# A change to a kernel

A Trainium2 kernel in raw Bass. Each change is traced through the code before it is run; then its result is given, and at the end why.

## The inputs

From the reference program:

~~~python
D_MODEL = 1024
BATCH = 1
SEQ = 512
DEPTH = 1
HEAD_DIM = 64
ATTN_WIDTH = D_MODEL // 2
N_ATTN_HEADS = ATTN_WIDTH // HEAD_DIM
N_KV_HEADS = 2
KV_WIDTH = N_KV_HEADS * HEAD_DIM
WINDOW = 128
BLOCK = 128
ROPE_THETA = 500000.0
ROTARY_DIM = HEAD_DIM // 4
POOL_WINDOWS = (2, 4, 8, 16)
N_POOL_GROUPS = len(POOL_WINDOWS)
POOL_WIDTH = D_MODEL // 2
POOL_GROUP_WIDTH = POOL_WIDTH // N_POOL_GROUPS
MIX_WIDTH = ATTN_WIDTH + POOL_WIDTH
IN_WIDTH = ATTN_WIDTH + 2 * KV_WIDTH + POOL_WIDTH
D_FF = 2816
EPS = 1e-6
DEPTH_2 = 2
CHUNK = 64
ROPE_THETA_2 = 10000.0
A_Q_HEADS = (D_MODEL // 2) // HEAD_DIM
A_KV_HEADS = A_Q_HEADS // 4
A_WINDOW = 128
A_PREV_CHUNKS = A_WINDOW // CHUNK
B_KEY_DIM = 128
B_VAL_DIM = 128
B_HEADS = (D_MODEL // 2) // B_VAL_DIM
B_BLOCK = 32
C_HEADS = D_MODEL // HEAD_DIM
C_PREV_CHUNKS = 8
REL_CLIP = 128
CONV_WIDTH = 3
A_Q_DIM = A_Q_HEADS * HEAD_DIM
A_KV_DIM = A_KV_HEADS * HEAD_DIM
B_QK_DIM = B_HEADS * B_KEY_DIM
B_V_DIM = B_HEADS * B_VAL_DIM
def setup_inputs(seed=0):
    out = dict(first_inputs(seed))
    for name, value in second_inputs(seed + 1).items():
        if name != "x":
            out[name + "_2"] = value
    return out
def setup_inputs(seed=0):
    import zlib
    import numpy as np
    out = dict(_drawn_inputs(seed))
    spreads = {}
    factors = {'sink_logits': 64.0, 'even_sinks_2': 64.0, 'hgrn_norm_w_2': 7.749, 'ffn_conv_b_2': 3.335}
    for name, (base, spread) in spreads.items():
        noise = np.random.default_rng([zlib.crc32(name.encode()), seed]).standard_normal(out[name].shape)
        drawn = base * np.exp(spread * noise) if base else spread * noise
        out[name] = jnp.asarray(drawn.astype(out[name].dtype))
    for name, factor in factors.items():
        out[name] = (out[name] * factor).astype(out[name].dtype)
    return out
~~~

## The kernel

This version passes the check below. Parts that the changes do not touch are left out, as marked.

~~~python
import concourse.bass as bass
import numpy as np
from concourse import mybir
from contextlib import ExitStack
F32 = mybir.dt.float32
F32R = mybir.dt.float32r
U32 = mybir.dt.uint32
ALU = mybir.AluOpType
ACT = mybir.ActivationFunctionType
P = 128
T = 512
D = 1024
KD = D // P
F = 2816
KF = F // P
NB = T // P
# ... lines 17 to 19 left out
PAIR = 2 * KD * P
# ... lines 21 to 36 left out
NVEC = _c
# ... lines 38 to 50 stand in the diff
PAIR_TILES = []
for _s in STAGES:
    _s.q0, _s.g0 = _q, _g
# ... lines 54 to 57 left out
BY = {s.name: s for s in STAGES}
for _n, _x, _r in (("up1", 0, 0), ("in1", 1, 1), ("up2", 2, 2), ("in2", 3, 4), ("up3", 4, 6), ("in3", 5, 8), ("up4", 6, 10)):
    BY[_n].x_index, BY[_n].stat = _x, _r
# ... lines 61 to 63 left out
    BY[_n].x_index, BY[_n].stat, BY[_n].next_norm, BY[_n].factor = _x, _r, (COL[_v] if _v else None), _f
NW = COL["norm_w_2"]
BARRIERS = {
    "down2": dict(kind="final", col=COL["final_norm"], next_col=NW + 0 * KD, x_index=3, stat=4, h0=0),
    "out2": dict(kind="post", col=NW + 1 * KD, next_col=NW + 2 * KD, x_index=4, stat=6, h0=8),
    "down3": dict(kind="post", col=NW + 3 * KD, next_col=NW + 4 * KD, x_index=5, stat=8, h0=16),
    "out3": dict(kind="post", col=NW + 5 * KD, next_col=NW + 6 * KD, x_index=6, stat=10, h0=24),
# ... lines 71 to 80 stand in the diff
    for _h in range(_a["heads"]):
        for _n in range(NB):
# ... lines 83 to 88 left out
def chunk(t, m, width=T):
    if isinstance(m, int):
        return t[:, m * width:(m + 1) * width]
    return t[:, bass.ds(m * width, width)]
def column(t, c):
    return t[:, c:c + 1] if isinstance(c, int) else t[:, bass.ds(c, 1)]
def repeat(eng, n, body, first=0, last=0):
    first = min(first, n)
    last = min(last, n - first)
# ... lines 98 to 107 left out
def build(nc, x_t, vecs, weights, mixer_consts, pool_tab, small_consts, pool_w, sinks, rel_bias, out_t, scratch, skew, stop=None):
    names = [s.name for s in STAGES]
    stages = STAGES if stop is None else STAGES[:names.index(stop) + 1]
    last_pair = stages[-1].q0 + stages[-1].pairs
# ... lines 112 to 118 stand in the diff
            t = at(name, [P, words], dt, place[0])
            place[0] += (words * 4 + 31) // 32 * 32
            return t
        def sem(name):
            return ctx.enter_context(nc.semaphore(name))
        act_at = place[0]
        act = new("act", 2 * KF * T, F32R)
        x_at = place[0]
        x_split = new("x_split", 2 * KD * T, F32R)
        h = new("h", KD * T)
        raw = new("raw", 2 * PAIR)
        w_hi = new("w_hi", 2 * PAIR, F32R)
        w_lo = new("w_lo", 2 * PAIR, F32R)
# ... lines 132 to 137 left out
        ssum = new("ssum", T)
        rstd = new("rstd", T)
# ... lines 140 to 143 left out
        arena_words = (place[0] - base + 3) // 4
# ... lines 145 to 151 stand in the diff
        mask = mconst[:, 2 * T:2 * T + 384]
        perm = mconst[:, 2 * T + 384:3 * T]
        pick = [mconst[:, 3 * T + g * P:3 * T + (g + 1) * P] for g in range(2)]
# ... lines 155 to 170 stand in the diff
        csum = up_at("csum", T + 1 + 2 * PAD, 19)
        pool_e = up_at("pool_e", T + 1, 21)
        hf, hq, hg, hv = (proj[:, k * T:(k + 4) * T] for k in (0, 4, 8, 12))
        he, hk, hc = up_at("he", 4 * T, 28), up_at("hk", 4 * T, 32), up_at("hc", 4 * T, 40)
# ... lines 175 to 185 stand in the diff
        hi_rounded = sem("hi_rounded")
        lo_rounded = sem("lo_rounded")
        pair_done = sem("pair_done")
        evacuated = sem("evacuated")
# ... lines 190 to 198 left out
        x_ready = sem("x_ready")
# ... lines 200 to 205 left out
        rstd_ready = sem("rstd_ready")
# ... lines 207 to 213 left out
        const_landed = sem("const_landed")
        tab_landed = sem("tab_landed")
        sink_landed = sem("sink_landed")
        rope_ps = sem("rope_ps")
        rope_done = sem("rope_done")
        kdup_done = sem("kdup_done")
        v_ps = sem("v_ps")
        v_done = sem("v_done")
        scores_ps = sem("scores_ps")
        neg_max = sem("neg_max")
# ... lines 224 to 227 left out
        weighed = sem("weighed")
        far_ready = sem("far_ready")
        csum_done = sem("csum_done")
        csum_used = sem("csum_used")
# ... lines 232 to 237 stand in the diff
        hg_sig = sem("hg_sig")
# ... lines 239 to 261 left out
        NEG, ROW, INV = (tiny[:, 16 * k:16 * (k + 1)] for k in range(3))
# ... lines 263 to 318 stand in the diff
                u = step - LAG_T
                if 0 <= u < len(units):
                    nk = units[u][4]
                    pe.wait_ge(probs_normed, u0 + u + 1)
# ... lines 323 to 329 stand in the diff
                    c, hh, n, lo, nk = units[u]
# ... lines 331 to 350 stand in the diff
                for g in range(4):
                    pe.wait_ge(pool_diff, g + 1)
                    pe.matmul(bank(4 + g), pw[:, g * P:(g + 1) * P], pool_d[g][:, :], start=True, stop=True).then_inc(pool_ps, 1)
# ... lines 354 to 365 stand in the diff
                    eng.wait_ge(probs_t_ps, u0 + u + 1)
                    if u >= 2:
                        eng.wait_ge(weighed, u0 + u - 1)
                    w = units[u][4] * P
                    eng.activation(prob_t[:, (u % 2) * T:(u % 2) * T + w], bank(3 + u % 2)[:, 0:w], ACT.Copy).then_inc(probs_t, 1)
# ... lines 371 to 389 stand in the diff
                    eng.activation(chunk(mix_hi, 4 + g), bank(4 + g), ACT.Copy, scale=column(vec, COL["pool_scale"] + g))\
                        .then_inc(mix_hi_ready, 1)
        def attention_dve(eng, a, link):
            at_, units = ATTENTIONS[a], ATTENTIONS[a]["units"]
            u0, nc_ = at_["u0"], at_["heads"] // 2
            eng.wait_ge(evacuated, projected(a))
            eng.wait_ge(const_landed, 16 * (a + 1))
# ... lines 397 to 401 left out
            def rotated(out, plain, turned, done, count):
                link(eng.tensor_tensor(rot_a[:, :], plain, cos, ALU.mult))
                link(eng.tensor_tensor(rot_b[:, :], turned, sin, ALU.mult))
                eng.tensor_tensor(out, rot_a[:, :], rot_b[:, :], ALU.add).then_inc(done, 1)
                eng.wait_ge(done, count)
            def rotate(c):
                eng.wait_ge(rope_ps, 6 * a + 2 + c + 1)
                rotated(chunk(proj, at_["q"] + c), chunk(proj, at_["q"] + c), bank(7), rope_done, 4 * a + c + 1)
            def window_sums(g):
                if g:
                    eng.wait_ge(csum_used, g)
# ... lines 413 to 423 stand in the diff
                    c, hh, n, lo, nk = units[u]
# ... lines 425 to 431 stand in the diff
                    k = stat_col(c, hh, n)
# ... lines 433 to 446 stand in the diff
                    eng.wait_ge(mix_hi_ready, KD * a + c + 1)
# ... lines 448 to 454 stand in the diff
            if a == 0:
                for g in range(4):
                    eng.wait_ge(mix_hi_ready, 4 + g + 1)
                    eng.scalar_tensor_tensor(chunk(mix_lo, 4 + g), bank(4 + g), column(vec, COL["pool_scale"] + g),
                                             chunk(mix_hi, 4 + g).bitcast(F32), ALU.mult, ALU.subtract).then_inc(mix_ready, 1)
        def pool_gpsimd(eng):
            for g, w in enumerate(POOL_WINDOWS):
# ... lines 462 to 467 left out
                eng.tensor_tensor(pool_e[:, :], pool_e[:, :], ptab[:, g * TAIL:g * TAIL + T + 1], ALU.mult).then_inc(pool_step, 1)
                eng.wait_ge(pool_step, 2 * g + 1)
                eng.tensor_tensor(pool_d[g][:, :], pool_e[:, 0:T], pool_e[:, 1:T + 1], ALU.add).then_inc(pool_step, 1)
                eng.wait_ge(pool_step, 2 * g + 2)
                eng.tensor_tensor(pool_d[g][:, :], pool_d[g][:, :], chunk(proj, 6 + g), ALU.subtract).then_inc(pool_diff, 1)
        def skewed(hd):
# ... lines 474 to 492 stand in the diff
            for hd in range(4):
                for n in range(NB):
                    ins = pe.transpose(bank(4 + hd)[:, n * P:(n + 1) * P], src[:, hd * T + n * P:hd * T + (n + 1) * P], ident)
                ins.then_inc(hg_tp, 1)
        def hgrn_pe(pe):
            pe.wait_ge(mix_ready, KD + 4)
            pe.wait_ge(hg_q, 3)
            def mean_square(hd):
                pe.wait_ge(hg_osq, hd + 1)
                for n in range(NB):
                    ins = pe.matmul(bank(7)[:, n:n + 1], osq[:, n * P:(n + 1) * P], mean_head[:, 0:1], start=True, stop=True)
# ... lines 504 to 571 left out
            def split(hd):
                eng.wait_ge(hg_norm, hd + 1)
                eng.activation(chunk(mix_hi, 4 + hd), up[:, :], ACT.Copy).then_inc(mix_hi_ready, 1)
# ... lines 575 to 719 left out
        def _(pe):
# ... lines 721 to 725 left out
            def mean_squares(r):
                pe.wait_ge(vec_landed, 32)
                pe.wait_ge(ssum_ready, KD * (r + 1))
                for n in range(NB):
                    ins = pe.matmul(bank(STATS_BANK)[:, n:n + 1], ssum[:, n * P:(n + 1) * P], mean_d[:, 0:1], start=True, stop=True)
                ins.then_inc(ms_ready, 1)
            def spread_roots(r):
                pe.wait_ge(diag_ready, r + 1)
                pe.matmul(bank(STATS_BANK), mean_d, rstd[:, :], start=True, stop=True).then_inc(spread, 1)
            def product(b, hi, lo, rhs_hi, rhs_lo, start, stop):
                pe.matmul(bank(b), hi, rhs_hi, start=start, stop=False)
                pe.matmul(bank(b), hi, rhs_lo, start=False, stop=False)
# ... lines 738 to 752 stand in the diff
                    stats_at = 2 if st.name in ("up1", "in1", "up2") else 4
                    def body(i, u=2, st=st, r_hi=r_hi, r_lo=r_lo, ready=ready, mixed=mixed, stats_at=stats_at):
                        for s in range(u):
                            slot, pair_bank = (st.q0 + s) % 2, (st.g0 + s) % 2
                            wait(pe, lo_rounded, st.q0 + s + 1 + 2 * i)
                            wait(pe, evacuated, st.g0 + s - 1 + 2 * i)
# ... lines 759 to 811 left out
        def round_weights(eng, q, i, per):
            slot = q % 2
            wait(eng, raw_landed[slot], 16 * (q // 2 + 1) + 8 * per * i)
            wait(eng, pair_done, q - 1 + per * i)
            n = PAIR_TILES[q] * P
            w = slice(slot * PAIR, slot * PAIR + n)
            eng.activation(w_hi[:, w], raw[:, w], ACT.Copy).then_inc(hi_rounded, 1)
        def rest_weights(eng, q, i, per):
            slot = q % 2
            wait(eng, hi_rounded, q + 1 + per * i)
            n = PAIR_TILES[q] * P
            w = slice(slot * PAIR, slot * PAIR + n)
            eng.tensor_tensor(w_lo[:, w], raw[:, w], w_hi[:, w].bitcast(F32), ALU.subtract).then_inc(lo_rounded, 1)
        def square(eng, r, m, src, parity):
            wait_act(eng, ssum_ready, KD * r + m - 1)
            eng.activation(chunk(sq, parity), src, ACT.Square).then_inc(sq_ready, 1)
        def add_square(eng, r, m, parity):
            wait(eng, sq_ready, KD * r + m + 1)
            wait(eng, ssum_ready, KD * r + m)
            eng.tensor_tensor(ssum[:, :], ssum[:, :], chunk(sq, parity), ALU.add).then_inc(ssum_ready, 1)
# ... lines 832 to 847 left out
        def _(eng):
            def root(r):
                wait(eng, ms_ready, r + 1)
                eng.activation(std4, bank(STATS_BANK)[:, 0:NB], ACT.Sqrt, bias=lbs[:, 31:32]).then_inc(std_ready, 1)
# ... lines 852 to 861 left out
            for st in stages:
                if st.name == "out1":
                    attention_act(eng, 0)
# ... lines 865 to 872 stand in the diff
                f0 = KF * ("up1", "up2", "up3", "up4").index(st.name) if st.name.startswith("up") else 0
# ... lines 874 to 884 left out
                def pair_step(i, s, per, st=st, f0=f0):
# ... lines 886 to 905 left out
# ... lines 906 to 912 stand in the diff
# ... lines 913 to 933 left out
        def _(eng):
            steps = [0]
            def link(ins):
                steps[0] += 1
                ins.then_inc(dve_step, 1)
                eng.wait_ge(dve_step, steps[0])
            def inverse(r):
                wait(eng, std_ready, r + 1)
                link(eng.reciprocal(inv4, std4))
                eng.scalar_tensor_tensor(rstd[:, :].rearrange("p (n t) -> p n t", t=P), ident[:, None, :].to_broadcast([P, NB, P]),
                                         float(D), inv4[:, :, None].to_broadcast([P, NB, P]), ALU.mult, ALU.mult)\
                    .then_inc(diag_ready, 1)
                wait(eng, spread, r + 1)
# ... lines 947 to 953 left out
            for st in stages:
                if st.name == "out1":
                    attention_dve(eng, 0, link)
# ... lines 957 to 964 stand in the diff
                    eng.tensor_copy(rstd[:, :], bank(STATS_BANK)).then_inc(rstd_ready, 1)
                    eng.wait_ge(rstd_ready, ("up1", "in1", "up2", "in2", "up3", "in3", "up4").index(st.name) + 1)
# ... lines 967 to 982 left out
                def pair_step(i, s, per, st=st, f0=f0, conv0=conv0, layer=layer):
# ... lines 984 to 1016 left out
                    elif st.kind == "in" or s % 2:
                        wait_act(eng, pair_done, done)
                        ms = [2 * s + 4 * i, 2 * s + 1 + 4 * i] if st.kind == "in" else [s // 2 + 2 * i]
                        for k, m in enumerate(ms):
                            if st.evac == "add":
                                ins = eng.scalar_tensor_tensor(chunk(h, m), bank(b + k), st.factor, chunk(h, m), ALU.mult, ALU.add)
                            else:
                                ins = eng.tensor_copy(chunk(y, m), bank(b + k))
# ... lines 1025 to 1031 left out
                    if st.evac in ("silu", "conv"):
# ... lines 1033 to 1039 stand in the diff
                            if st.name == "in2":
# ... lines 1041 to 1070 left out
        def _(eng):
# ... lines 1072 to 1078 left out
            eng.wait_ge(table_landed, 48)
# ... lines 1080 to 1096 stand in the diff
                        wait(eng, scaled_ready, bar["h0"] - 8 + m + 1)
                        eng.tensor_tensor(chunk(h, m), chunk(h, m), (gate, gated)[m % 2][:, :], ALU.add).then_inc(h_ready, 1)
            if stop is not None:
                eng.wait_ge(evacuated, stages[-1].g0 + stages[-1].groups)
# ... lines 1101 to 1109 left out
def lay_out(inputs):
# ... lines 1111 to 1114 left out
    def tiles(w):
        k, m = w.shape
# ... lines 1117 to 1122 stand in the diff
    w["up1"] = twin(a["ffn1_w_gate"][0], a["ffn1_w_up"][0])
# ... lines 1124 to 1128 left out
    w["in2"] = pairs(tiles(a["even_w_in_2"][0])[IN2_ORDER])
# ... lines 1130 to 1137 stand in the diff
    arrays["pool_w"] = a["pool_w"][0].transpose(1, 0, 2).reshape(P, 4 * P)
# ... lines 1139 to 1204 left out
~~~

## The check

Each version is built for the chip and then run in the instruction-level simulator with its race detector on. The run must end, and the outputs must be finite and agree with the reference within bounds. A version can fail by a data race, a semaphore race, a deadlock, NaN or inf, wrong values, a read of memory that it has not written, or a refusal by the build. The simulator fills memory that was never written with NaN and refuses most reads of bytes that still belong to an earlier tile.

## Change 1, to the kernel above

~~~diff
--- before.py
+++ after.py
@@ -38,13 +38,14 @@
 class Stage:
     def __init__(self, name, kind, pairs, groups, evac):
         self.name, self.kind, self.pairs, self.groups, self.evac = name, kind, pairs, groups, evac
+        self.woven = evac in ("stream", "split")
 STAGES = [
     Stage("up1", "in", KF, KF, "silu"), Stage("down1", "down", 2 * KD, KD, "add"),
     Stage("in1", "in", 5, 5, "project"), Stage("out1", "in", KD // 2, KD // 2, "add"),
     Stage("up2", "in", KF, KF, "silu"), Stage("down2", "down", 2 * KD, KD, "add"),
     Stage("in2", "in", 11, 11, "project"), Stage("out2", "in", KD // 2, KD // 2, "hold"),
     Stage("up3", "in", KF, KF, "conv"), Stage("down3", "down", 2 * KD, KD, "hold"),
-    Stage("in3", "in", 12, 12, "project"), Stage("out3", "in", KD // 2, KD // 2, "hold"),
+    Stage("in3", "in", 12, 24, "stream"), Stage("out3", "in", KD // 2, 2 * KD, "split"),
     Stage("up4", "in", KF, KF, "conv"), Stage("down4", "down", 2 * KD, KD, "hold"),
 ]
 _q = _g = 0
@@ -71,10 +72,13 @@
     "down4": dict(kind="post", col=NW + 7 * KD, next_col=None, x_index=None, stat=None, h0=32),
 }
 IN2_ORDER = [*range(10, 14), *range(6, 10), *range(18, 22), *range(14, 18), *range(0, 6)]
+IN3_ORDER = [t for c in range(KD) for t in (c, KD + c, 2 * KD + c)]
+FIRST = 6
+SLOT = 6
+SLOTS_BEFORE = 4
 ATTENTIONS = [
     dict(heads=8, grouped=True, back=1, ahead=1, q=0, k=4, v=5),
     dict(heads=8, grouped=True, back=1, ahead=0, q=16, k=20, v=21),
-    dict(heads=16, grouped=False, back=NB, ahead=0, q=0, k=8, v=16),
 ]
 for _i, _a in enumerate(ATTENTIONS):
     _a["units"] = []
@@ -112,7 +116,7 @@
     with ExitStack() as ctx:
         base = nc.sbuf_base
         place = [(base + 31) // 32 * 32]
-        SLOT = T * 4
+        ROOM = T * 4
         def at(name, shape, dt, offset):
             return nc.alloc_sbuf_tensor_at(name, shape, dt, offset=offset)
         def new(name, words, dt=F32):
@@ -145,7 +149,7 @@
         ctx.enter_context(nc.sbuf_tensor("arena", [P, arena_words], F32))
         ident, mean_d, mean_head = small[:, 0:P], small[:, P:2 * P], small[:, 2 * P:3 * P]
         proj = at("proj", [P, 24 * T], F32, act_at)
-        mconst = at("mconst", [P, 4 * T], F32, act_at + 24 * SLOT)
+        mconst = at("mconst", [P, 4 * T], F32, act_at + 24 * ROOM)
         mix_hi = act[:, 28 * T:36 * T]
         mix_lo = act[:, 36 * T:44 * T]
         cos, sin = mconst[:, 0:T], mconst[:, T:2 * T]
@@ -155,16 +159,16 @@
         pick_perm = [mconst[:, 3 * T + (2 + g) * P:3 * T + (3 + g) * P] for g in range(2)]
         squares = at("squares", [P, KD * T], F32, act_at)
         y = at("y", [P, KD * T], F32, x_at)
-        xs = lambda n, words, k: at(n, [P, words], F32, x_at + k * SLOT)
+        xs = lambda n, words, k: at(n, [P, words], F32, x_at + k * ROOM)
         rot_a, rot_b = xs("rot_a", T, 0), xs("rot_b", T, 1)
         kdup = xs("kdup", 2 * T, 2)
         v_tok = xs("v_tok", 2 * T, 4)
         spare = [xs(f"spare{k}", T, k) for k in (0, 1, 14, 15)]
         near = [xs(f"near{k}", T, k) for k in range(6, 12)]
-        score = [near[:2] + [spare[s]] for s in (2, 2, 0)]
-        prob = [near[2:] + [spare[s]] for s in (3, 3, 1)]
+        score = near[:2] + [spare[2]]
+        prob = near[2:] + [spare[3]]
         prob_t = xs("prob_t", 2 * T, 12)
-        up_at = lambda n, words, k: at(n, [P, words], F32, act_at + k * SLOT)
+        up_at = lambda n, words, k: at(n, [P, words], F32, act_at + k * ROOM)
         pw = up_at("pw", 4 * P, 11)
         pool_d = [up_at(f"pool_d{g}", T, k) for g, k in enumerate((10, 12, 13, 23))]
         ptab = up_at("ptab", 4 * TAIL, 14)
@@ -175,11 +179,17 @@
         state = [xs("state0", 4 * T, 8), xs("state1", 4 * T, 12)]
         s_t = up_at("s_t", 2 * T, 20)
         osq = up_at("osq", T, 22)
-        biases = [up_at("bias0", T, 35), up_at("bias1", T, 43)]
         reset = up_at("reset", T, 23)
+        ring = up_at("ring", 9 * T, 0)
+        weigh = up_at("weigh", 4 * T, 9)
+        turned = up_at("turned", 4 * T, 13)
+        v_turned = up_at("v_turned", 2 * T, 17)
+        biases = up_at("biases", 4 * T, 19)
+        mask3 = up_at("mask3", P, 23)
         ps = ctx.enter_context(nc.psum_tensor("ps", [P, 8 * T], F32))
         bank = lambda b, n=1: ps[:, b * T:(b + n) * T]
         STATS_BANK, WARM_BANK = 4, 7
+        OUT_BANK, V_BANK, SCORE_BANK, TURN_BANK = 1, 3, 4, 6
         raw_landed = [sem(f"raw_landed{k}") for k in range(2)]
         x_landed = [sem(f"x_landed{k}") for k in range(X_LOADS)]
         vec_landed = sem("vec_landed")
@@ -232,6 +242,18 @@
         pool_diff = sem("pool_diff")
         pool_ps = sem("pool_ps")
         bias_landed = [sem(f"bias_landed{k}") for k in range(2)]
+        part_done = sem("part_done")
+        w_v_ps = sem("w_v_ps")
+        w_v_done = sem("w_v_done")
+        w_scores = sem("w_scores")
+        w_max = sem("w_max")
+        w_probs = sem("w_probs")
+        w_normed = sem("w_normed")
+        w_turned = sem("w_turned")
+        w_copied = sem("w_copied")
+        w_weighed = sem("w_weighed")
+        w_mix_hi = sem("w_mix_hi")
+        w_mix = sem("w_mix")
         bias_scaled = sem("bias_scaled")
         bias_ready = sem("bias_ready")
         table_landed = sem("table_landed")
@@ -263,56 +285,46 @@
         std4, inv4 = tiny[:, 112:116], tiny[:, 116:120]
         sink_col, neg_sink, decay = tiny[:, 80:96], tiny[:, 96:112], tiny[:, 128:192]
         lb_m, lb_e, lb_s, lb, lb_rest = (tiny[:, 192 + 8 * k:200 + 8 * k] for k in range(5))
-        IN = ("in1", "in2", "in3")
-        LAG_N, LAG_T, LAG_V, LAG_MIX, AHEAD = 2, 4, 5, 6, (3, 3, 9)
+        IN = ("in1", "in2")
+        LAG_N, LAG_T, LAG_V, LAG_MIX, AHEAD = 2, 4, 5, 6, (3, 3)
         def projected(a):
             s = BY[IN[a]]
             return s.g0 + s.groups
         def stat_col(c, hh, n):
             k = 8 * (c % 2) + 4 * hh + n
             return slice(k, k + 1)
-        def key_bias(a, c, hh, n, lo, nk):
-            if a < 2:
-                off = (lo - (n - 1)) * P
-                return mask[:, off:off + nk * P]
-            off = (NB - 1 - n) * P
-            return biases[hh][:, off:off + nk * P]
+        def key_bias(n, lo, nk):
+            off = (lo - (n - 1)) * P
+            return mask[:, off:off + nk * P]
         def attention_pe(pe, a):
             at_, units = ATTENTIONS[a], ATTENTIONS[a]["units"]
             u0, nc_ = at_["u0"], at_["heads"] // 2
             pe.wait_ge(evacuated, projected(a))
             pe.wait_ge(const_landed, 16 * (a + 1))
-            def values(c):
-                b = 3 if a < 2 else 7
-                src = at_["v"] + (c if a == 2 else 0)
+            def values():
+                src = at_["v"]
                 for n in range(NB):
-                    ins = pe.transpose(bank(b)[:, n * P:(n + 1) * P], proj[:, src * T + n * P:src * T + (n + 1) * P], ident)
+                    ins = pe.transpose(bank(3)[:, n * P:(n + 1) * P], proj[:, src * T + n * P:src * T + (n + 1) * P], ident)
                 ins.then_inc(v_ps, 1)
             def rotate(c):
                 pe.matmul(bank(7), perm, chunk(proj, at_["q"] + c), start=True, stop=True).then_inc(rope_ps, 1)
-            if a < 2:
-                for g in range(2):
-                    pe.matmul(bank(7 - 2 * g), pick[g], chunk(proj, at_["k"]), start=True, stop=True)
-                    pe.matmul(bank(6 - 2 * g), pick_perm[g], chunk(proj, at_["k"]), start=True, stop=True).then_inc(rope_ps, 1)
-                values(0)
-                pe.wait_ge(kdup_done, 2 * a + 1)
-                rotate(0)
-                pe.wait_ge(v_done, a + 1)
-            else:
-                values(0)
+            for g in range(2):
+                pe.matmul(bank(7 - 2 * g), pick[g], chunk(proj, at_["k"]), start=True, stop=True)
+                pe.matmul(bank(6 - 2 * g), pick_perm[g], chunk(proj, at_["k"]), start=True, stop=True).then_inc(rope_ps, 1)
+            values()
+            pe.wait_ge(kdup_done, 2 * a + 1)
+            rotate(0)
+            pe.wait_ge(v_done, a + 1)
             for step in range(len(units) + LAG_MIX + 1):
                 if step < len(units):
                     c, hh, n, lo, nk = units[step]
-                    if hh == 0 and n == 0 and a < 2:
+                    if hh == 0 and n == 0:
                         pe.wait_ge(rope_done, 4 * a + c + 1)
                         pe.wait_ge(kdup_done, 2 * a + 2)
                     if step >= 3:
                         pe.wait_ge(neg_max, u0 + step - 2)
                     rows = slice(64 * hh, 64 * hh + 64)
-                    if a < 2:
-                        k_ap = kdup[rows, (c // 2) * T + lo * P:(c // 2) * T + (lo + nk) * P]
-                    else:
-                        k_ap = proj[rows, (at_["k"] + c) * T + lo * P:(at_["k"] + c) * T + (lo + nk) * P]
+                    k_ap = kdup[rows, (c // 2) * T + lo * P:(c // 2) * T + (lo + nk) * P]
                     qs = (at_["q"] + c) * T + n * P
                     pe.matmul(bank(step % 3)[:, 0:nk * P], proj[rows, qs:qs + P], k_ap, start=True, stop=True)\
                         .then_inc(scores_ps, 1)
@@ -323,7 +335,7 @@
                     if u >= 2:
                         pe.wait_ge(probs_t, u0 + u - 1)
                     for j in range(nk):
-                        ins = pe.transpose(bank(3 + u % 2)[:, j * P:(j + 1) * P], prob[a][u % 5][:, j * P:(j + 1) * P], ident)
+                        ins = pe.transpose(bank(3 + u % 2)[:, j * P:(j + 1) * P], prob[u % 5][:, j * P:(j + 1) * P], ident)
                     ins.then_inc(probs_t_ps, 1)
                 u = step - LAG_V
                 if 0 <= u < len(units):
@@ -331,20 +343,15 @@
                     if hh == 0 and n == 0:
                         if c >= 2:
                             pe.wait_ge(mix_ready, KD * a + c - 1)
-                        if a == 2:
-                            pe.wait_ge(v_done, 2 + c + 1)
                     pe.wait_ge(probs_t, u0 + u + 1)
                     for j in range(nk):
-                        vc = (lo + j) * P + (64 * (c // 2) if a < 2 else (c % 2) * T + 64 * hh)
+                        vc = (lo + j) * P + 64 * (c // 2)
                         ins = pe.matmul(bank(5 + c % 2)[64 * hh:64 * hh + 64, n * P:(n + 1) * P], v_tok[:, vc:vc + 64],
                                         prob_t[:, (u % 2) * T + j * P:(u % 2) * T + (j + 1) * P], start=j == 0, stop=j == nk - 1)
                     ins.then_inc(weighed, 1)
                 c, e = divmod(step - AHEAD[a], 8)
                 if e == 0 and 0 <= c < nc_ - 1:
-                    if a < 2:
-                        rotate(c + 1)
-                    else:
-                        values(c + 1)
+                    rotate(c + 1)
             if a == 0:
                 pe.wait_ge(mix_ready, nc_)
                 pe.wait_ge(tab_landed, 32)
@@ -354,12 +361,8 @@
         def attention_act(eng, a):
             at_, units = ATTENTIONS[a], ATTENTIONS[a]["units"]
             u0, nc_ = at_["u0"], at_["heads"] // 2
-            def values(c):
-                eng.wait_ge(v_ps, (a if a < 2 else 2 + c) + 1)
-                if a == 2 and c >= 2:
-                    eng.wait_ge(weighed, u0 + 8 * (c - 1))
-                eng.activation(chunk(v_tok, c % 2 if a == 2 else 0), bank(7 if a == 2 else 3), ACT.Copy).then_inc(v_done, 1)
-            values(0)
+            eng.wait_ge(v_ps, a + 1)
+            eng.activation(chunk(v_tok, 0), bank(3), ACT.Copy).then_inc(v_done, 1)
             for step in range(len(units) + LAG_MIX + 1):
                 u = step - LAG_T
                 if 0 <= u < len(units):
@@ -371,19 +374,16 @@
                 if step < len(units):
                     c, hh, n, lo, nk = units[step]
                     k = stat_col(c, hh, n)
-                    w = nk * P + (a < 2)
+                    w = nk * P + 1
                     eng.wait_ge(neg_max, u0 + step + 1)
                     if step >= 5:
                         eng.wait_ge(probs_t_ps, u0 + step - 4)
-                    eng.activation(prob[a][step % 5][:, 0:w], score[a][step % 3][:, 0:w],
+                    eng.activation(prob[step % 5][:, 0:w], score[step % 3][:, 0:w],
                                    ACT.Exp, bias=NEG[:, k], scale=-1.0, accum_out=ROW[:, k]).then_inc(probs, 1)
                 c, e = divmod(step - 7 - LAG_MIX, 8)
                 if e == 0 and 0 <= c < nc_:
                     eng.wait_ge(weighed, u0 + 8 * c + 8)
                     eng.activation(chunk(mix_hi, c), bank(5 + c % 2), ACT.Copy).then_inc(mix_hi_ready, 1)
-                c, e = divmod(step - AHEAD[a], 8)
-                if e == 0 and 0 <= c < nc_ - 1 and a == 2:
-                    values(c + 1)
             if a == 0:
                 for g in range(4):
                     eng.wait_ge(pool_ps, g + 1)
@@ -413,11 +413,10 @@
                 u = chunk(proj, 6 + g)
                 link(eng.tensor_tensor_scan(csum[:, PAD + 1:PAD + 1 + T], gate[:, :], u, 0.0, ALU.mult, ALU.add))
                 eng.tensor_copy(csum[:, PAD + 1 + T:], csum[:, PAD + T:PAD + T + 1].to_broadcast([P, PAD])).then_inc(csum_done, 1)
-            if a < 2:
-                for g in range(2):
-                    eng.wait_ge(rope_ps, 6 * a + g + 1)
-                    rotated(chunk(kdup, g), bank(7 - 2 * g), bank(6 - 2 * g), kdup_done, 2 * a + g + 1)
-                rotate(0)
+            for g in range(2):
+                eng.wait_ge(rope_ps, 6 * a + g + 1)
+                rotated(chunk(kdup, g), bank(7 - 2 * g), bank(6 - 2 * g), kdup_done, 2 * a + g + 1)
+            rotate(0)
             for step in range(len(units) + LAG_MIX + 1):
                 u = step - LAG_N
                 if 0 <= u < len(units):
@@ -425,7 +424,7 @@
                     k = stat_col(c, hh, n)
                     eng.wait_ge(probs, u0 + u + 1)
                     link(eng.reciprocal(INV[:, k], ROW[:, k]))
-                    p = prob[a][u % 5][:, 0:nk * P]
+                    p = prob[u % 5][:, 0:nk * P]
                     eng.tensor_scalar(p, p, INV[:, k], None, ALU.mult).then_inc(probs_normed, 1)
                 if step < len(units):
                     c, hh, n, lo, nk = units[step]
@@ -433,14 +432,11 @@
                     eng.wait_ge(scores_ps, u0 + step + 1)
                     if step >= 3:
                         eng.wait_ge(probs, u0 + step - 2)
-                    if a == 2 and n == 0:
-                        eng.wait_ge(bias_ready, 2 * c + hh + 1)
                     s = 8 * a + 2 * c + hh
-                    if a < 2:
-                        eng.tensor_copy(score[a][step % 3][:, nk * P:nk * P + 1], neg_sink[:, s:s + 1])
-                    eng.tensor_tensor_reduce(out=score[a][step % 3][:, 0:nk * P], in0=bank(step % 3)[:, 0:nk * P],
-                                             in1=key_bias(a, c, hh, n, lo, nk), scale=-0.125,
-                                             scalar=neg_sink[:, s:s + 1] if a < 2 else 3e38, op0=ALU.add, op1=ALU.min,
+                    eng.tensor_copy(score[step % 3][:, nk * P:nk * P + 1], neg_sink[:, s:s + 1])
+                    eng.tensor_tensor_reduce(out=score[step % 3][:, 0:nk * P], in0=bank(step % 3)[:, 0:nk * P],
+                                             in1=key_bias(n, lo, nk), scale=-0.125,
+                                             scalar=neg_sink[:, s:s + 1], op0=ALU.add, op1=ALU.min,
                                              accum_out=NEG[:, k]).then_inc(neg_max, 1)
                 c, e = divmod(step - 7 - LAG_MIX, 8)
                 if e == 0 and 0 <= c < nc_:
@@ -448,7 +444,7 @@
                     eng.tensor_tensor(chunk(mix_lo, c), bank(5 + c % 2), chunk(mix_hi, c).bitcast(F32), ALU.subtract)\
                         .then_inc(mix_ready, 1)
                 c, e = divmod(step - AHEAD[a], 8)
-                if e == 0 and 0 <= c < nc_ - 1 and a < 2:
+                if e == 0 and 0 <= c < nc_ - 1:
                     rotate(c + 1)
                 if a == 0 and step % 8 == 2 and step // 8 < 4:
                     window_sums(step // 8)
@@ -474,19 +470,132 @@
             return skew[hd, 0:5 * P * P].rearrange("(p w) -> p w", w=5 * P)[:, P - 1:P - 1 + T]
         def bias_gpsimd(eng):
             for hd in range(16):
-                k = hd % 2
+                own = chunk(biases, hd % 4)
                 if hd == 0:
                     eng.wait_ge(table_landed, 64)
                     eng.wait_ge(const_landed, 48)
-                if hd >= 2:
-                    eng.wait_ge(neg_max, ATTENTIONS[2]["u0"] + 4 * (hd - 1))
-                eng.dma_start(biases[k][:, :], skewed(hd))\
-                    .then_inc(bias_landed[k], 16)
-                eng.wait_ge(bias_landed[k], 16 * (hd // 2 + 1))
-                eng.tensor_scalar(biases[k][:, :], biases[k][:, :], 8.0, None, ALU.mult).then_inc(bias_scaled, 1)
+                if hd >= 4:
+                    eng.wait_ge(w_max, 8 * (hd // 2 - 1))
+                eng.dma_start(own, skewed(hd)).then_inc(bias_landed[hd % 2], 16)
+                eng.wait_ge(bias_landed[hd % 2], 16 * (hd // 2 + 1))
+                eng.tensor_scalar(own, own, 8.0, None, ALU.mult).then_inc(bias_scaled, 1)
                 eng.wait_ge(bias_scaled, hd + 1)
-                own = biases[k][:, 3 * P:T]
-                eng.tensor_tensor(own, own, mask[:, 0:P], ALU.add).then_inc(bias_ready, 1)
+                eng.tensor_tensor(own[:, 3 * P:T], own[:, 3 * P:T], mask3[:, :], ALU.add).then_inc(bias_ready, 1)
+        IN3, OUT3 = BY["in3"], BY["out3"]
+        def split_block(g):
+            if g <= FIRST * KD:
+                i, k = divmod(g - 1, FIRST)
+                return i, k, k == FIRST - 1
+            i, k = divmod(g - 1 - FIRST * KD, KD - FIRST)
+            return KD + i, FIRST + k, k == KD - FIRST - 1
+        def split_wait(eng, st, g):
+            i = split_block(g)[0]
+            if g % (2 * KD) == 0:
+                eng.wait_ge(pair_done, st.q0 + g // (2 * KD))
+            else:
+                eng.wait_ge(part_done, IN3.groups // 2 + i + 1 - (i >= KD))
+        STEPS = KD * NB
+        def keys(c, n):
+            return (3 * c + 1) % 9 * T, (n + 1) * P
+        def weigh_at(u, hh):
+            return chunk(weigh, u % 2 * 2 + hh)
+        def turned_at(u):
+            return turned[:, u % 2 * 2 * T:(u % 2 + 1) * 2 * T].rearrange("p (a t) -> p a t", a=2)
+        def row_col(u, hh=0, n=1):
+            return slice(2 * (u % 4) + hh, 2 * (u % 4) + hh + n)
+        def slot_pe(pe, i):
+            u = i - 2
+            if 0 <= u < STEPS:
+                n = u % NB
+                pe.wait_ge(w_normed, u + 1)
+                if u >= 1:
+                    pe.wait_ge(w_copied, u)
+                for hh in range(2):
+                    for j in range(n + 1):
+                        ins = pe.transpose(bank(TURN_BANK + hh)[:, j * P:(j + 1) * P], weigh_at(u, hh)[:, j * P:(j + 1) * P], ident)
+                ins.then_inc(w_turned, 1)
+            if 0 <= i < STEPS:
+                c, n = divmod(i, NB)
+                if n == 0:
+                    pe.wait_ge(evacuated, IN3.g0 + 3 * c + 3)
+                if i >= 1:
+                    pe.wait_ge(w_max, 2 * i)
+                qs, (ks, w) = 3 * c % 9 * T + n * P, keys(c, n)
+                for hh in range(2):
+                    rows = slice(64 * hh, 64 * hh + 64)
+                    ins = pe.matmul(bank(SCORE_BANK + hh)[:, 0:w], ring[rows, qs:qs + P], ring[rows, ks:ks + w], start=True, stop=True)
+                ins.then_inc(w_scores, 1)
+                if n == 0:
+                    vs = (3 * c + 2) % 9 * T
+                    if c >= 1:
+                        pe.wait_ge(w_v_done, c)
+                    for j in range(NB):
+                        ins = pe.transpose(bank(V_BANK)[:, j * P:(j + 1) * P], ring[:, vs + j * P:vs + (j + 1) * P], ident)
+                    ins.then_inc(w_v_ps, 1)
+            u = i - 3
+            if 0 <= u < STEPS:
+                c, n = divmod(u, NB)
+                pe.wait_ge(w_copied, u + 1)
+                if n == 0:
+                    pe.wait_ge(w_v_done, c + 1)
+                    if c >= 1:
+                        pe.wait_ge(w_mix, c)
+                for j in range(n + 1):
+                    for hh in range(2):
+                        vc = c % 2 * T + j * P + 64 * hh
+                        ins = pe.matmul(bank(OUT_BANK)[64 * hh:64 * hh + 64, n * P:(n + 1) * P], v_turned[:, vc:vc + 64],
+                                        turned_at(u)[:, hh, j * P:(j + 1) * P], start=j == 0, stop=j == n)
+                ins.then_inc(w_weighed, 1)
+        def slot_act(eng, i):
+            u = i - 2
+            if 0 <= u < STEPS:
+                w = (u % NB + 1) * P
+                eng.wait_ge(w_turned, u + 1)
+                if u >= 2:
+                    eng.wait_ge(w_weighed, u - 1)
+                both = bank(TURN_BANK, 2).rearrange("p (a t) -> p a t", a=2)
+                eng.activation(turned_at(u)[:, :, 0:w], both[:, :, 0:w], ACT.Copy).then_inc(w_copied, 1)
+            c, n = divmod(i - 7, NB)
+            if n == 0 and 0 <= c < KD:
+                eng.wait_ge(w_weighed, NB * (c + 1))
+                eng.activation(chunk(mix_hi, c), bank(OUT_BANK), ACT.Copy).then_inc(w_mix_hi, 1)
+            if 0 <= i < STEPS:
+                c, n = divmod(i, NB)
+                w = (n + 1) * P
+                for hh in range(2):
+                    eng.wait_ge(w_max, 2 * i + hh + 1)
+                    eng.activation(weigh_at(i, hh)[:, 0:w], weigh_at(i, hh)[:, 0:w], ACT.Exp, bias=NEG[:, row_col(i, hh)], scale=-1.0,
+                                   accum_out=ROW[:, row_col(i, hh)]).then_inc(w_probs, 1)
+                if n == 0:
+                    eng.wait_ge(w_v_ps, c + 1)
+                    if c >= 2:
+                        eng.wait_ge(w_weighed, NB * (c - 1))
+                    eng.activation(chunk(v_turned, c % 2), bank(V_BANK), ACT.Copy).then_inc(w_v_done, 1)
+        def slot_dve(eng, i, link):
+            u = i - 1
+            if 0 <= u < STEPS:
+                w = (u % NB + 1) * P
+                eng.wait_ge(w_probs, 2 * u + 2)
+                link(eng.reciprocal(INV[:, row_col(u, 0, 2)], ROW[:, row_col(u, 0, 2)]))
+                for hh in range(2):
+                    p = weigh_at(u, hh)[:, 0:w]
+                    ins = eng.tensor_scalar(p, p, INV[:, row_col(u, hh)], None, ALU.mult)
+                ins.then_inc(w_normed, 1)
+            if 0 <= i < STEPS:
+                c, n = divmod(i, NB)
+                w, off = (n + 1) * P, (NB - 1 - n) * P
+                eng.wait_ge(w_scores, i + 1)
+                for hh in range(2):
+                    if n == 0:
+                        eng.wait_ge(bias_ready, 2 * c + hh + 1)
+                    bias = chunk(biases, c % 2 * 2 + hh)
+                    eng.tensor_tensor_reduce(out=weigh_at(i, hh)[:, 0:w], in0=bank(SCORE_BANK + hh)[:, 0:w],
+                                             in1=bias[:, off:off + w], scale=-0.125, scalar=3e38, op0=ALU.add, op1=ALU.min,
+                                             accum_out=NEG[:, row_col(i, hh)]).then_inc(w_max, 1)
+            c, n = divmod(i - 7, NB)
+            if n == 0 and 0 <= c < KD:
+                eng.wait_ge(w_mix_hi, c + 1)
+                eng.tensor_tensor(chunk(mix_lo, c), bank(OUT_BANK), chunk(mix_hi, c).bitcast(F32), ALU.subtract).then_inc(w_mix, 1)
         def state_col(b):
             return slice((b - 1) * P, b * P)
         def hgrn_transpose(pe, src):
@@ -738,15 +847,58 @@
                 return pe.matmul(bank(b), lo, rhs_hi, start=False, stop=stop)
             def tile_of(w, slot, t):
                 return w[:, slot * PAIR + t * P:slot * PAIR + (t + 1) * P]
+            def stream_pe(pe, st):
+                own = {2: TURN_BANK, 3: TURN_BANK + 1}
+                for g in range(1, KD * st.groups + 1):
+                    j, k = divmod(g - 1, KD)
+                    q = st.q0 + j // 2
+                    if k == 0 and j % 2 == 0:
+                        pe.wait_ge(lo_rounded, q + 1)
+                    if k == 0 and j not in own:
+                        pe.wait_ge(evacuated, st.g0 + j - 1)
+                    if j == 0:
+                        pe.wait_ge(x_ready, KD * st.x_index + k + 1)
+                    t = j % 2 * KD + k
+                    last = product(own.get(j, 2 * ((st.g0 + j) % 2)), tile_of(w_hi, q % 2, t), tile_of(w_lo, q % 2, t),
+                                   chunk(x_split, k), chunk(x_split, KD + k), k == 0, k == KD - 1)
+                    if k == KD - 1:
+                        last.then_inc(pair_done if j % 2 else part_done, 1)
+                    if g == 2 * KD + 2:
+                        mean_squares(st.stat)
+                    if g == 3 * KD:
+                        spread_roots(st.stat)
+                    if g % SLOT == 0:
+                        slot_pe(pe, g // SLOT - 1 - SLOTS_BEFORE)
+            def split_pe(pe, st):
+                for g in range(1, KD * KD + 1):
+                    i, k, end = split_block(g)
+                    q, t = st.q0 + (g - 1) // (2 * KD), (g - 1) % (2 * KD)
+                    if t == 0:
+                        pe.wait_ge(lo_rounded, q + 1)
+                    if k in (0, FIRST):
+                        pe.wait_ge(evacuated, st.g0 + i - 1)
+                    if i in (0, KD):
+                        pe.wait_ge(w_mix, k + 1)
+                    last = product(2 * ((st.g0 + i) % 2), tile_of(w_hi, q % 2, t), tile_of(w_lo, q % 2, t),
+                                   chunk(mix_hi, k), chunk(mix_lo, k), k in (0, FIRST), end)
+                    if t == 2 * KD - 1:
+                        last.then_inc(pair_done, 1)
+                    elif end:
+                        last.then_inc(part_done, 1)
+                    if g % SLOT == 0 and g <= FIRST * KD:
+                        slot_pe(pe, KD * IN3.groups // SLOT + g // SLOT - 1 - SLOTS_BEFORE)
             for st in stages:
                 if st.name == "out1":
                     attention_pe(pe, 0)
                 if st.name == "out2":
                     attention_pe(pe, 1)
                     hgrn_pe(pe)
+                if st.name == "in3":
+                    stream_pe(pe, st)
+                    continue
                 if st.name == "out3":
-                    attention_pe(pe, 2)
-                if st.kind == "in":
+                    split_pe(pe, st)
+                elif st.kind == "in":
                     mixed = st.evac in ("add", "hold")
                     r_hi, r_lo = (mix_hi, mix_lo) if mixed else (x_split[:, 0:KD * T], x_split[:, KD * T:])
                     ready = (mix_ready, KD * ("out1", "out2", "out3").index(st.name)) if mixed else (x_ready, KD * st.x_index)
@@ -865,8 +1017,25 @@
                 if st.name == "out2":
                     attention_act(eng, 1)
                     hgrn_act(eng)
+                if st.name == "in3":
+                    for g in range(1, KD * st.groups + 1):
+                        if g % SLOT == 0:
+                            slot_act(eng, g // SLOT - 1 - SLOTS_BEFORE)
+                        if g % (2 * KD) == 0:
+                            round_weights(eng, st.q0 + g // (2 * KD) + 1, 0, 0)
+                        if g == 2 * KD + 2:
+                            root(st.stat)
+                    continue
                 if st.name == "out3":
-                    attention_act(eng, 2)
+                    for g in range(1, KD * KD + 1):
+                        if g % SLOT == 0 and g <= FIRST * KD:
+                            slot_act(eng, KD * IN3.groups // SLOT + g // SLOT - 1 - SLOTS_BEFORE)
+                        if g % (2 * KD) == 0 and g < KD * KD:
+                            round_weights(eng, st.q0 + g // (2 * KD) + 1, 0, 0)
+                        i, _, end = split_block(g)
+                        if end and i >= KD:
+                            eng.wait_ge(evacuated, st.g0 + i + 1)
+                            square(eng, st.stat, i - KD, chunk(y, i - KD), i % 2)
                 if st.kind == "in" and st.evac in ("silu", "conv", "project"):
                     round_weights(eng, st.q0 + 2, 0, 0)
                     root(st.stat)
@@ -906,7 +1075,9 @@
                     if st.evac in ("silu", "conv"):
                         wait_act(eng, prod_ready, f0 + 1 + f)
                         eng.activation(chunk(act, f), prod[:, :], ACT.Copy).then_inc(prod_hi, 1)
-                if st.kind == "in":
+                if st.woven:
+                    pass
+                elif st.kind == "in":
                     def body(i, u=2, st=st):
                         for s in range(u):
                             pair_step(i, s, 2)
@@ -957,8 +1128,44 @@
                 if st.name == "out2":
                     attention_dve(eng, 1, link)
                     hgrn_dve(eng, link)
+                if st.name == "in3":
+                    for g in range(1, KD * st.groups + 1):
+                        if g % SLOT == 0:
+                            slot_dve(eng, g // SLOT - 1 - SLOTS_BEFORE, link)
+                        if g == 2 * KD + 2:
+                            inverse(st.stat)
+                            eng.tensor_copy(rstd[:, :], bank(STATS_BANK)).then_inc(rstd_ready, 1)
+                            eng.wait_ge(rstd_ready, 6)
+                        for j in (0, 1, 2) if g == 3 * KD else (g // KD - 1,) if g % KD == 0 and g > 3 * KD else ():
+                            if j % 2:
+                                eng.wait_ge(pair_done, st.q0 + j // 2 + 1)
+                            else:
+                                eng.wait_ge(part_done, j // 2 + 1)
+                            b = {2: TURN_BANK, 3: TURN_BANK + 1}.get(j, 2 * ((st.g0 + j) % 2))
+                            eng.tensor_tensor(chunk(ring, j % 9), bank(b), rstd[:, :], ALU.mult).then_inc(evacuated, 1)
+                        if g % (2 * KD) == 0:
+                            rest_weights(eng, st.q0 + g // (2 * KD) + 1, 0, 0)
+                    continue
                 if st.name == "out3":
-                    attention_dve(eng, 2, link)
+                    link(eng.memset(ssum[:, :], 0.0))
+                    for g in range(1, KD * KD + 1):
+                        if g % SLOT == 0 and g <= FIRST * KD:
+                            slot_dve(eng, KD * IN3.groups // SLOT + g // SLOT - 1 - SLOTS_BEFORE, link)
+                        i, _, end = split_block(g)
+                        m = i % KD
+                        if end:
+                            split_wait(eng, st, g)
+                            b = 2 * ((st.g0 + i) % 2)
+                            if i < KD:
+                                eng.tensor_copy(chunk(y, m), bank(b)).then_inc(evacuated, 1)
+                            else:
+                                eng.wait_ge(evacuated, st.g0 + m + 1)
+                                eng.tensor_tensor(chunk(y, m), bank(b), chunk(y, m), ALU.add).then_inc(evacuated, 1)
+                                if m:
+                                    add_square(eng, st.stat, m - 1, (m - 1) % 2)
+                        if g % (2 * KD) == 0 and g < KD * KD:
+                            rest_weights(eng, st.q0 + g // (2 * KD) + 1, 0, 0)
+                    add_square(eng, st.stat, KD - 1, (KD - 1) % 2)
                 if st.kind == "in" and st.evac in ("silu", "conv", "project"):
                     rest_weights(eng, st.q0 + 2, 0, 0)
                     inverse(st.stat)
@@ -1033,7 +1240,9 @@
                         wait(eng, prod_hi, f0 + 1 + f)
                         eng.tensor_tensor(chunk(act, KF + f), prod[:, :], chunk(act, f).bitcast(F32), ALU.subtract)\
                             .then_inc(act_ready, 1)
-                if st.kind == "in":
+                if st.woven:
+                    pass
+                elif st.kind == "in":
                     def body(i, u=2, st=st):
                         for s in range(u):
                             pair_step(i, s, 2)
@@ -1080,17 +1289,19 @@
             eng.dma_start(skew.rearrange("h (p w) -> h p w", w=5 * P + 1)[:, :, 0:5 * P],
                           scratch[:, None, :].to_broadcast([16, P, 5 * P])).then_inc(table_landed, 16)
             for st in stages:
+                if st.name == "in3":
+                    eng.wait_ge(pair_done, st.q0)
+                    eng.dma_start(mask3[:, :], mixer_consts[2][:, 2 * T:2 * T + P]).then_inc(const_landed, 16)
+                    bias_gpsimd(eng)
                 if st.evac == "project":
                     eng.wait_ge(pair_done, st.q0)
-                    a = ("in1", "in2", "in3").index(st.name)
+                    a = ("in1", "in2").index(st.name)
                     eng.dma_start(mconst[:, :], mixer_consts[a]).then_inc(const_landed, 16)
                     if a == 0:
                         eng.dma_start(ptab[:, :], pool_tab).then_inc(tab_landed, 16)
                         eng.dma_start(pw[:, :], pool_w).then_inc(tab_landed, 16)
                 if st.name == "out1":
                     pool_gpsimd(eng)
-                if st.name == "out3":
-                    bias_gpsimd(eng)
                 if st.name in BARRIERS and BARRIERS[st.name]["kind"] == "post":
                     bar = BARRIERS[st.name]
                     for m in range(KD):
@@ -1117,6 +1328,10 @@
         return w.reshape(k // P, P, m // P, P).transpose(2, 1, 0, 3).reshape(m // P, P, k)
     def pairs(t):
         return t.reshape(-1, 2, P, t.shape[-1]).transpose(0, 2, 1, 3).reshape(-1, P, 2 * t.shape[-1])
+    def split(t):
+        both = [t[:, :, :FIRST * P], t[:, :, FIRST * P:]]
+        cols = [b.transpose(1, 0, 2).reshape(P, -1) for b in both]
+        return np.concatenate(cols, axis=1).reshape(P, -1, PAIR).transpose(1, 0, 2)
     def twin(g, u):
         return pairs(np.stack([tiles(g), tiles(u)], axis=1).reshape(2 * KF, P, D))
     w = {}
@@ -1130,8 +1345,8 @@
     w["out2"] = pairs(tiles(a["even_w_out_2"][0]))
     w["up3"] = twin(a["ffn_w_up_2"][0][:, :F], a["ffn_w_up_2"][0][:, F:])
     w["down3"] = tiles(a["ffn_w_down_2"][0])
-    w["in3"] = pairs(tiles(a["odd_w_in_2"][0]))
-    w["out3"] = pairs(tiles(a["odd_w_out_2"][0]))
+    w["in3"] = pairs(tiles(a["odd_w_in_2"][0])[IN3_ORDER])
+    w["out3"] = split(tiles(a["odd_w_out_2"][0]))
     w["up4"] = twin(a["ffn_w_up_2"][1][:, :F], a["ffn_w_up_2"][1][:, F:])
     w["down4"] = tiles(a["ffn_w_down_2"][1])
     arrays = {"x_t": x_t, "vecs": vecs, **{f"w_{n}": v for n, v in w.items()}}
~~~

### Trace

1. Hunks in order.
- `Stage` gains `woven`. in3 becomes 12 pairs/24 groups "stream"; out3 becomes 4 pairs/16 groups "split".
- `IN3_ORDER`, `FIRST=6`, `SLOT=6`, `SLOTS_BEFORE=4` are new; `ATTENTIONS` loses its third entry.
- Local `SLOT` becomes `ROOM`; `score`/`prob` lose the index `a`.
- Overlays in `act`: ring 0-8, weigh 9-12, turned 13-16, v_turned 17-18, biases 19-22, mask3 23. Banks: OUT 1, V 3, scores 4/5, turned 6/7.
- Twelve semaphores are added. Third-attention branches go. `bias_gpsimd` has four buffers.
- `slot_pe/act/dve`, `stream_pe`, `split_pe` and their ACT/DVE loops are new.
- Pool issues mask3 and biases at in3. `split()` lays out out3, and in3 is permuted.

2. Bases. Groups before in3: 22+8+5+4+22+8+11+4+22+8 = 114. Pairs: 22+16+5+4+22+16+11+4+22+16 = 138. So in3 has g0=114, q0=138; out3 has g0=138, q0=150; up4 has 154 and 154. All are even, so in in3 and out3 even groups use bank 0 and odd groups bank 2, except in3's groups 2 and 3, which use banks 6 and 7.

3. Slot numbering. in3 runs g=1..192, calling slots g//6-5, from -4 to 27. out3 calls 32+g//6-5 for g=6..48, from 28 to 35. Work needs score steps 0..31, weighed u=31 at slot 34, and mix c=7 at i-7=28, slot 35. All slots exist. Negative slots are harmless: `divmod(-8, 4)` gives c=-2, rejected by `0 <= c`.

4. in3 banks. Group j, other than 2 and 3, which go to banks 6 and 7 without this wait, waits `evacuated >= g0+j-1`, so every group up to j-2, the last user of its bank among them, is out. Could it overwrite group 3 before DVE reads it? PE at g=41 (j=5, k=0) waited g0+4, which includes j=3. Closed there. Bank 4: mean squares at g=18, spread at g=24, scores from g=30. Slot 0 waits `evacuated, IN3.g0+3`, behind DVE's copy of STATS_BANK and its `rstd_ready` wait of 6, the old index. ACT's root read precedes through `std_ready`.

5. Start-up deadlock? PE at g=17 needs `lo_rounded` 140, before any in3 rounding. g=33 needs 141, from DVE `rest_weights(140)` at g=16, behind ACT `round_weights(140)`, waiting `pair_done` 139, met by PE at g=16. At g=18 PE signals ms, ACT roots, DVE makes the diagonal and waits `spread`, issued at PE g=24 after `diag_ready`. DVE then evacuates j=0,1,2 with part_done 1, pair_done 139, part_done 2. PE reaches slot 0 at g=30. No cycle.

6. Slot i steady state. PE transposes u=i-2 need `w_normed` i-1 (DVE slot i-1) and `w_copied` i-2 (ACT slot i-1). Scores need `w_max` 2i from DVE slot i-1. Weighing u=i-3 needs `w_copied` i-2. At i=4c+3 PE waits `w_mix` c, made at DVE's slot i end. That needs `w_scores` i+1, issued earlier in PE's same slot, and `w_mix_hi` c, needing `w_turned` i-1 (also earlier in it) and `w_weighed` 4c, from PE slot 4c+2. It advances.

7. Buffer reuse. Weigh(i) is written by DVE after `w_scores` i+1; PE transposed u=i-2, the same buffer, before those scores, and matmuls complete in order as the Trainium skill's TensorE page says. Turned(u) waits `w_weighed` u-1, so u-2 has been read. v_turned c waits 4(c-1), all of c-2. Bank 3 waits `w_v_done` c. NEG/ROW/INV cycle over four steps; ROW(i) is read at DVE slot i+1, before `w_max` for i+4. The reciprocal is linked before its scalar use.

8. Ring. Group j+9 lands at DVE g=8j+80. For Q, j=3c, that is g=24c+80, after slot 4c+8 waited scores past 4c+3. For V, j=3c+2, overwritten at 24c+96; its transposes sat in slot 4c. Slot 4c asks 3c+3 evacuations, done at DVE g=24c+24 against PE g=24c+30. `IN3_ORDER` gives Q, K, V at 3c, 3c+1, 3c+2, matching `qs`, `keys`, `vs`.

9. Interleaved accumulation in bank 1: hh=0 and hh=1 groups are open together. The PSUM page makes the zero region bank × quadrant; rows 0-63 and 64-127 use different quadrants. A new n clears bits only, and finished columns keep data. ACT and DVE reads of bank 1 are serialized by `w_mix_hi`, and PE returns after `w_mix`. ACT's one read over banks 6 and 7 is allowed by the advanced page's multi-bank remark.

10. Biases. hd uses buffer hd%4, equal to c%2*2+hh. The reuse wait 8*(hd//2-1) counts eight maxima per c, so all of c-2 is read. `const_landed` 48 is the third const load. mask3 carries columns 2T..2T+P, formerly `mask[:, 0:P]`. Pool waits `pair_done` 138 first, so down3's reads of slots 19-23 are over.

11. out3. g=1..48 gives i=0..7, k=0..5; g=49..64 gives i=8..15, k=6,7. `split()` gives 8·768 then 8·256 columns, cut at 2048: the tile order g-1. Increments: `pair_done` at 16,32,48,64; among these only 48 and 64 end blocks, and `split_wait` chooses pair_done there. Other ends: part_done 12+i+1 for i≤6, then i=8 gives 20, matching the increments, since i=7 made none.

12. out3 progress. PE i=0 asks `w_mix` 1..6; c=5 is made at DVE slot 27 in in3. c=6 comes at slot 31 (g=24) and c=7 at slot 35 (g=48), before PE's g=49,50. Half sums: y written for i<8, awaited with `st.g0 + m + 1`, then added. y overlays x_split, whose last reads lie behind in3's final `pair_done`.

13. Squares. DVE memsets ssum with link. ACT square m waits evacuated g0+8+m+1 and ssum_ready 8r+m-1; DVE adds m-1 after evacuating m, and KD-1 at the end. The requested counts are produced. Rounding: in3 ends with 151, out3 with 154; who rounds 155 lies in omitted lines, as who rounded 139 does.

14. Names. `prob`, `score`, `key_bias` callers shown are updated. Both overlay lambdas and mconst use ROOM. The PE chain is `if out3 / elif in`, so out3 does not fall through; ACT and DVE take `pass`.

15. Weighing: no fault follows from the printed lines. The riskiest access is transposing into bank 7 over group 3, closed by PE's `evacuated` wait at j=5. The residue is the omitted barrier code around out3, where its old "hold" name could matter. The forecast is a pass.

Verdict before the run: it passes the check (chance of passing: 80 in 100).

### Result

The version passed the check. It also gave the right result on a Trainium2 chip.

## Why change 1 passed

A near version deadlocked:

~~~text
DeadlockException: Deadlock detected!
simulate(): machine quiescent with 15 timeline(s) still parked — deadlock:
  The program has branches, so an instruction said to be still to come may never run.
  Core 0: DVE is stuck at I-10029 (EventSemaphore, just before kernel.py:1199): rstd_ready (Sem127) is 6 and must be >= 7. Everything found on this core that a
~~~

From that version to this one:

~~~diff
--- before.py
+++ after.py
@@ -1135,5 +1135,6 @@
                         if g == 2 * KD + 2:
                             inverse(st.stat)
-                            link(eng.tensor_copy(rstd[:, :], bank(STATS_BANK)))
+                            eng.tensor_copy(rstd[:, :], bank(STATS_BANK)).then_inc(rstd_ready, 1)
+                            eng.wait_ge(rstd_ready, 6)
                         for j in (0, 1, 2) if g == 3 * KD else (g // KD - 1,) if g % KD == 0 and g > 3 * KD else ():
                             if j % 2:
~~~

The place most easily broken is the count on `rstd_ready`. The printed non-woven path copies the statistics bank with `.then_inc(rstd_ready, 1)`, then waits for the stage's fixed index in `("up1", "in1", "up2", "in2", "up3", "in3", "up4")` plus one. in3 now leaves through `continue`, so its own branch must still add the sixth increment. `eng.tensor_copy(rstd[:, :], bank(STATS_BANK)).then_inc(rstd_ready, 1)` does so, and `eng.wait_ge(rstd_ready, 6)` orders the copy before the ring evacuations that read `rstd`.

The near version had `link(eng.tensor_copy(...))`. `link` increments `dve_step` and waits on it, so the copy was ordered, but `rstd_ready` got nothing from in3. up1, in1, up2, in2 and up3 give 5 and up4 gives the sixth, while up4's wait asks 7. The message says just this: DVE stuck, `rstd_ready (Sem127) is 6 and must be >= 7`. That it is up4's wait is likely, since the message names no stage, but only its index gives 7. The other parked timelines are not listed.

The rule comes from code and message: a later wait on an absolute count needs every earlier stage's increment. The reported chip run gave the right result; the near version on a chip is not run.

The trace in hindsight. The forecast was right. Step 4 came closest to the deciding place: it noted DVE's "`rstd_ready` wait of 6, the old index" and used it for ordering bank 4. It did not carry the count on to up4, whose wait of 7 needs in3's increment; the near version failed there. Recounts hold: g0 114 and q0 138, slots -4 to 35, `part_done` 20 at i=8, last roundings 151 and 154. Steps 13 and 15 leave the rounding of pair 155 and the barrier around out3 to omitted lines. The pass settles both for the checked run.

To carry over. When a stage is moved out of a shared path into its own branch, list each semaphore the old path incremented and check the fixed counts that later stages wait for. A substitute that only orders the instruction locally, such as `link` here, does not supply that increment.
